# A change to a kernel

A Trainium2 kernel in raw Bass. Each change is traced through the code before it is run; then its result is given, and at the end why.

## The inputs

From the reference program:

~~~python
D_MODEL = 1024
BATCH = 1
SEQ = 256
DEPTH = 2
N_MIXERS = 2
N_HGRN_LAYERS = (DEPTH + 1) // 2
N_DSA_LAYERS = DEPTH // 2
HGRN_EXPAND = 128
HGRN_HEADS = D_MODEL // HGRN_EXPAND
HGRN_DK = HGRN_EXPAND
HGRN_DV = D_MODEL // HGRN_HEADS
HGRN_CHUNK = 32
ATT_HEADS = 16
ATT_HEAD_DIM = D_MODEL // ATT_HEADS
ATT_KV_HEADS = 2
ATT_GROUP = ATT_HEADS // ATT_KV_HEADS
IDX_HEADS = 8
IDX_HEAD_DIM = 64
TOPK_MAX = 256
Q_BLOCK = 128
DSA_SPLITS = (ATT_HEADS * ATT_HEAD_DIM, ATT_KV_HEADS * ATT_HEAD_DIM, ATT_KV_HEADS * ATT_HEAD_DIM,
              IDX_HEADS * IDX_HEAD_DIM, IDX_HEAD_DIM, IDX_HEADS)
DSA_IN_WIDTH = sum(DSA_SPLITS)
REL_BUCKETS = 32
REL_MAX_DIST = 128
D_FF = 2816
CONV_WIDTH = 3
EPS = 1e-6
NEG_BIG = -1e30
TINY = 1e-30
N_EVEN = (DEPTH + 1) // 2
N_ODD = DEPTH // 2
N_NORMS = 6
D_FF_2 = ((8 * D_MODEL // 3 + 127) // 128) * 128
FFN_RES = 0.5
SB_HEADS = 8
SB_HEAD_DIM = 64
SB_WIDTH = SB_HEADS * SB_HEAD_DIM
SB_BLOCK = 128
CONV_CH = D_MODEL // 2
def setup_inputs(seed=0):
    out = dict(first_inputs(seed))
    for name, value in second_inputs(seed + 1).items():
        if name != "x":
            out[name + "_2"] = value
    return out
def setup_inputs(seed=0):
    import zlib
    import numpy as np
    out = dict(_drawn_inputs(seed))
    spreads = {}
    factors = {'gla_b_gate_2': 8.0}
    for name, (base, spread) in spreads.items():
        noise = np.random.default_rng([zlib.crc32(name.encode()), seed]).standard_normal(out[name].shape)
        drawn = base * np.exp(spread * noise) if base else spread * noise
        out[name] = __import__('jax').numpy.asarray(drawn.astype(out[name].dtype))
    for name, factor in factors.items():
        out[name] = (out[name] * factor).astype(out[name].dtype)
    return out
~~~

## The kernel

This version passes the check below. Parts that the changes do not touch are left out, as marked.

~~~python
from contextlib import ExitStack
import math
import numpy as np
import concourse.bass as bass
from concourse import mybir
F32 = mybir.dt.float32
F32R = mybir.dt.float32r
BF16 = mybir.dt.bfloat16
U8 = mybir.dt.uint8
ALU = mybir.AluOpType
ACT = mybir.ActivationFunctionType
AX_X = mybir.AxisListType.X
P = 128
D = 1024
SEQ = 256
NTB = SEQ // P
NK = D // P
# ... lines 18 to 26 left out
HG_HEADS = 8
# ... lines 28 to 38 left out
Z_BANK = (0, 1, 2, 3, 2, 3, 4, 6)
TAPS_AHEAD, TAPS_BETWEEN = 64, 8
BUCKETS = 32
MAX_DIST = 128
LEVELS = [1, 2, 4, 8, 16, 32, 64]
DISTS = 3 * P
BIAS_ROWS = 16
WARM_HEADS = 3
EACH = [slice(c, c + 1, 1) for c in range(NK)]
PAIRS = [slice(c, c + 2, 1) for c in range(0, NK, 2)]
HYB_IN = ((2, 6), (3, 8), (2, 0), (3, 2), (0, 7), (1, 9), (2, 1), (3, 3))
GLA_REST = (0, 1, 2, 3)
FIRST_BANK = 2
DSA_QUERIES, DSA_KEYS = ((0, 0), (1, 1), (3, 2), (0, 3)), 2
CROSS_BANK = {HG_HEADS: 4, GLA_HEADS: 5}
WIDE = 2 * SLAB
HALF_K = NK // 2
HGRN_PAIRS = ((0, 1), (2, 3), (0, 1), (2, 3))
GLA_PAIRS = ((3, 0), (1, 2), (3, 0))
NEXT_PIECES = (2, 2, 1, 2, 1)
HGRN_OUT, DSA_OUT, HYB_OUT, GLA_OUT = (2, 3, 0, 1), (0, 1, 2, 3), (0, 1, 2, 3), (1, 2, 3, 0)
# ... lines 60 to 66 stand in the diff
    row, col = i[:, None], i[None, :]
    c[:, IDENT:IDENT + P] = np.eye(P)
    c[:, CAUSAL:CAUSAL + P] = np.where(col > row, NEG_BIG, 0.0)
    c[:, STRICT:STRICT + P] = np.where(row >= col, -2.0 ** 100, 0.0)
    c[:, TRI:TRI + P] = np.where(row >= col, -1.0, 0.0)
    c[:, ONES:ONES + P] = -1.0
    dist = np.maximum(255 - np.arange(DISTS), 0)
    exact = BUCKETS // 2
    far = np.maximum(dist, exact).astype(np.float32)
    large = exact + (np.log(far / np.float32(exact)) / np.float32(math.log(MAX_DIST / exact))
                     * np.float32(BUCKETS - exact)).astype(np.int32)
    bucket = np.where(dist < exact, dist, np.minimum(large, BUCKETS - 1))
    c[bucket, ONEHOT + np.arange(DISTS)] = 1.0
    masks = np.zeros((P, len(LEVELS), P), np.float32)
    for n, m in enumerate(LEVELS):
        same = row // (2 * m) == col // (2 * m)
        masks[:, n] = same & (row // m % 2 == 0) & (col // m % 2 == 1)
    return c, masks
def group_of(groups, k):
    return next(n for n, g in enumerate(groups) if k in range(NK)[g])
class Tally:
# ... lines 88 to 99 left out
        self.dmas[slot] += 16 * dmas
        return u, self.dmas[slot]
    def skip(self, slot, n):
        self.uses[slot] += n
        self.dmas[slot] += 16 * n
def build(nc, A, out):
    with ExitStack() as ctx:
        def sb(name, shape, dt=F32):
            return ctx.enter_context(nc.sbuf_tensor(name, shape, dt))
        def sem(name):
            return ctx.enter_context(nc.semaphore(name))
        raw = [sb(f"raw{s}", [P, 2048]) for s in range(RING)]
        w_hi = [sb(f"w_hi{s}", [P, 2048], F32R) for s in range(RING)]
        w_lo = [sb(f"w_lo{s}", [P, 2048], F32R) for s in range(RING)]
        h = sb("h", [P, NTB, D])
        x_pair = sb("x_pair", [P, NK, 2, SEQ], F32R)
        x_hi, x_lo = x_pair[:, :, 0, :], x_pair[:, :, 1, :]
        xn = sb("xn", [P, NTB, D])
        g_hi = sb("g_hi", [P, 2, SEQ], F32R)
        g_lo = sb("g_lo", [P, 2, SEQ], F32R)
        const = sb("const", [P, CONST_COLS])
# ... lines 121 to 131 stand in the diff
        ssq_eps = small[:, 112:114]
        std = small[:, 4:6]
        rstd = small[:, 6:8]
        eps_col = small[:, 152:153]
        head_ssq = small[:, 8:24]
        head_std = small[:, 40:56]
        head_rstd = small[:, 56:72]
        lb = small[:, 72:80]
        one_minus_lb = small[:, 80:88]
        lb_a = small[:, 88:96]
        lb_b = small[:, 96:104]
        top8 = small[:, 104:112]
        ln_stats = small[:, 128:140]
        ln_mv = small[:, 140:144]
        ln_std = small[:, 144:146]
        ln_rstd = small[:, 146:148]
        def words(a, n):
            return arena[:, a:a + n]
        proj = words(0, 16 * 512).rearrange("p (s n) -> p s n", n=512)
        ff_c = words(0, 1024).rearrange("p (b g t) -> p b g t", b=2, g=2)
        ff_s = words(1024, 512).rearrange("p (b t) -> p b t", b=2)
# ... lines 153 to 173 left out
        ]:
            row_of[name] = n_rows
            done, n = 0, src.shape[0]
# ... lines 177 to 196 left out
        zeros_set, first_in, rows_in, tables_in = sem("zeros_set"), sem("first_in"), sem("rows_in"), sem("tables_in")
# ... lines 198 to 273 left out
        def dsa_views():
            return dict(
# ... lines 276 to 281 left out
                score=words(5120, 512).rearrange("p (b s) -> p b s", b=2), rest=words(5632, SEQ),
# ... lines 283 to 295 left out
        def halves(t, m):
            v = t.rearrange("p (n two m) -> p n two m", two=2, m=m)
# ... lines 298 to 303 left out
        def turned_chunks(tb, g, base=4):
# ... lines 305 to 308 left out
        def v_of(la, tb, hd, dv):
            c = hd * dv
            return la["v"][:, c // SLAB, tb * SLAB + c % SLAB:tb * SLAB + c % SLAB + dv]
        @block.sync
        def _(sp):
            ring = Uses()
            def load(slot, pieces):
                u, _ = ring.take(slot, len(pieces))
# ... lines 317 to 337 left out
            def load_out(w, slots, order):
                for s in order:
                    load(s, [(raw_rows(s), row_slab(w, slots.index(s) * SLAB))])
# ... lines 341 to 386 left out
            sp.dma_start(const[:, CAUSAL:ZEROS], A["shape_const"][:, CAUSAL:ZEROS]).then_inc(tables_in, 16)
# ... lines 388 to 393 left out
            load_out(hgrn_out, HGRN_OUT, range(RING))
# ... lines 395 to 422 left out
            load_out(gla_out, GLA_OUT, GLA_OUT)
# ... lines 424 to 427 left out
            sp.wait_ge(stored, 16 * NTB)
        @block.gpsimd
        def _(pool):
            ring = Uses()
            def low(slot, u):
                pool.wait_ge(hi_done[slot], u + 1)
                pool.tensor_tensor(w_lo[slot][:, :], raw[slot][:, :], w_hi[slot][:, :].bitcast(F32), ALU.subtract)\
                    .then_inc(slab_ready[slot], 1)
            def low_one(slot):
                u, _ = ring.take(slot)
                low(slot, u)
            def low_four(n):
                with pool.Fori(0, n) as i:
                    for s in range(RING):
                        low(s, i + ring.uses[s])
                for s in range(RING):
                    ring.skip(s, n)
            def ffn_elsewhere(f):
                a, b, c, d = FFN_SLOTS[f]
                ring.skip(a, NF)
                ring.skip(b, 2)
# ... lines 449 to 455 stand in the diff
            ffn_elsewhere(0)
            for s, n in enumerate((3, 2, 2, 2)):
                ring.skip(s, n)
            pool.wait_ge(bias_in, 16 * (P // BIAS_ROWS))
            dsa = dsa_views()
            for tb in range(NTB):
                pool.wait_ge(at_mask, tb + 1)
                if tb:
                    pool.wait_ge(at_bias, 4)
                for g in range(0, ATT_HEADS, 4):
                    S = (tb + 1) * P
                    dst = bias_x[:, g:g + 4, :] if tb else dsa["bias_0"][:, g:g + 4, :]
                    pool.tensor_tensor(dst, bias_x[:, g:g + 4, SEQ - S:SEQ],
                                       dsa["mask"][:, tb, 0:S].unsqueeze(1).broadcast_to([P, 4, S]), ALU.add).then_inc(at_bias, 1)
            for s in (1, 2, 3, 0):
                low_one(s)
            ffn_elsewhere(1)
            ffn_elsewhere(2)
            for s in range(RING):
                ring.skip(s, 1)
# ... lines 476 to 481 left out
        def _(act):
# ... lines 483 to 559 left out
            def split_block(tb, groups, gains, base=4, at={}):
                before = want(turned, NK // 2) - NK // 2
                for g, gain in zip(groups, gains):
# ... lines 563 to 566 left out
            def split_normed(tb, name, i, at={}):
                split_block(tb, EACH, [col(name, i * NK + c) for c in range(NK)], 4, at)
# ... lines 569 to 692 left out
            def columns(a, z, times):
                act.wait_ge(rows_turned, times)
                act.activation(cols[:, a:z], ps[:, 0:2, :].rearrange("p b n -> p (b n)")[:, a:z], ACT.Copy).then_inc(cols_ready, 1)
            columns(0, n_first, 1)
# ... lines 697 to 699 left out
            for g in PAIRS:
# ... lines 701 to 705 left out
            def linear_attention(H, values, gates, groups, gains):
                for pair, j in values:
                    high_one(pair[0])
                    evacuate_pair(pair, la["v"][:, j:j + 2, :])
                    high_one(pair[1])
                gate = la["gate"].rearrange("p (s n) -> p s n", n=512)
                for pair, j in gates:
                    high_one(pair[0])
                    evacuate_pair(pair, gate[:, j:j + 2, :], ACT.Silu)
                    high_one(pair[1])
                preload(ACT.Sqrt)
                for tb in range(NTB):
                    act.wait_ge(la_out, want(la_out))
                    act.activation(la["sq"][tb], ps[:, 2 * tb:2 * tb + 2, :].rearrange("p b n -> p (b n)"), ACT.Square)\
                        .then_inc(la_sq, 1)
                    act.wait_ge(la_ssq, want(la_ssq))
                    act.activation(head_std[:, tb * H:tb * H + H], head_ssq[:, tb * H:tb * H + H], ACT.Sqrt, scale=H / D,
                                   bias=eps_col).then_inc(la_std, 1)
                for tb in range(NTB):
                    split_block(tb, groups, gains)
# ... lines 726 to 732 left out
            columns(n_first, n_rows, 2)
# ... lines 734 to 737 left out
            act.dma_start(bias_dram, bias_vec[0:ATT_HEADS, :].unsqueeze(1).broadcast_to([ATT_HEADS, BIAS_ROWS, DISTS]))\
# ... lines 739 to 742 left out
            two = list(zip(HGRN_PAIRS, (0, 2)))
            linear_attention(HG_HEADS, two, two, PAIRS, [col("hgrn_gate_norm")] * 4)
            def fetch_gain(src):
                act.dma_start(gain_row, src.unsqueeze(0).broadcast_to([P, D])).then_inc(gain_in, 16)
            def normed_ffn(f, norm, updates, conv=False, f_conv=0, after_out=True, last=None, half=False, gain=None, first=True):
                a, b_, c_, _ = FFN_SLOTS[f]
# ... lines 749 to 751 left out
                if after_out and first:
# ... lines 753 to 810 left out
            def exps(n):
                S = (n // ATT_HEADS + 1) * P
# ... lines 813 to 822 left out
            for tb in range(NTB):
                split_block(tb, PAIRS, [1.0] * 4, HEADS_BANK[tb])
# ... lines 825 to 836 left out
            for l in range(2):
# ... lines 838 to 919 left out
                else:
# ... lines 921 to 942 left out
                    linear_attention(GLA_HEADS, [(GLA_PAIRS[0], 2)], [(GLA_PAIRS[1], 0), (GLA_PAIRS[2], 2)], EACH,
                                     [col("gla_norm_g_2", c % 2) for c in range(NK)])
                out_last = (HYB_OUT, GLA_OUT)[l][RING - 1]
                normed_ffn(3 + 2 * l, ("norm_g_2", l * 6 + 4), updates + 1, last=out_last, gain=A["norm_g_2"][l, 5],
                           first=l == 1)
# ... lines 948 to 955 left out
        def _(dve):
# ... lines 957 to 990 left out
            def split_block(tb, groups, gains, base=4, at={}):
                for g, gain in zip(groups, gains):
# ... lines 993 to 998 left out
            def split_normed(tb, name, i, at={}):
                split_block(tb, EACH, [col(name, i * NK + c) for c in range(NK)], 4, at)
# ... lines 1001 to 1065 left out
            def low_one(slot):
                u, _ = lows.take(slot)
# ... lines 1068 to 1070 left out
            def low_part(slot, part):
                at = slice(0, 1280) if part == 0 else slice(1280, 2048)
                if part == 0:
                    u, _ = lows.take(slot)
# ... lines 1075 to 1081 left out
            def residual_ffn(f, norm, out_slots, normed=False, first=True):
                a, b_, _, _ = FFN_SLOTS[f]
# ... lines 1084 to 1094 left out
                if first:
# ... lines 1096 to 1246 left out
            def linear_attention(la, H, dv, groups, gains, value_lows, elsewhere, low_after, last_lows=()):
                q, k, qt, f = la["q"], la["k"], la["qt"], la["f"]
                scores = la["scores"]
                W = H // 2 * SEQ
# ... lines 1251 to 1253 left out
                def decay(n, g):
                    if n == 0:
                        return group(f, g)
                    at = sum(H * SEQ >> j for j in range(1, n)) + g * (W >> n)
# ... lines 1258 to 1260 left out
                def masked(n, g):
                    m = LEVELS[n]
                    mask = level_mask[:, n, :].rearrange("p (n two m) -> p n two m", two=2, m=m)[:, :, 1, :]
                    mask = mask.unsqueeze(1).broadcast_to([P, H, P // (2 * m), m])
                    at = scores[:, g * H * P:(g + 1) * H * P]\
                        .rearrange("p (b n two m) -> p b n two m", b=H, two=2, m=m)[:, :, :, 1, :]
                    src = ps[:, 2 * (n % 2) + g, 0:H * 64].rearrange("p (b n m) -> p b n m", b=H, m=m)
                    dve.wait_ge(la_scores, want(la_scores))
                    dve.copy_predicated(at, mask, src).then_inc(la_masked, 1)
                def next_level(n, g):
# ... lines 1271 to 1274 left out
                    pair = decay(n, g).rearrange("p (n two) -> p n two", two=2)
                    lower, upper = pair[:, :, 0], pair[:, :, 1]
                    if n < len(LEVELS) - 1:
                        k_lo, q_up = halves(group(k, g), m)[0], halves(group(qt, g), m)[1]
                        to = [P, W // (2 * m), m]
                        by_lo, by_up = lower.unsqueeze(2).broadcast_to(to), upper.unsqueeze(2).broadcast_to(to)
                    else:
                        def block(t, tb, half):
                            return group(t, g).rearrange("p (h b two m) -> p h b two m", b=NTB, two=2, m=m)[:, :, tb, half, :]
                        def of_block(d, tb):
                            return d.rearrange("p (h b) -> p h b", b=NTB)[:, :, tb].unsqueeze(2).broadcast_to([P, H // 2, m])
# ... lines 1286 to 1293 left out
                for g in range(2):
                    dve.wait_ge(la_factors, base + g + 1)
                    near = la["near"][:, g * H * 64:g * H * 64 + H * 64].rearrange("p (n m) -> p n m", m=1)
# ... lines 1297 to 1301 left out
                for n in range(H // 2):
                    dve.wait_ge(la_scores, want(la_scores))
                    dve.tensor_tensor(by_head(scores, n), by_head(flat(n), 0),
                                      ident.unsqueeze(1).broadcast_to([P, 4, P]), ALU.mult).then_inc(la_masked, 1)
                dve.wait_ge(la_masked, want(la_masked, H // 2))
# ... lines 1307 to 1314 left out
                dve.wait_ge(la_scores, want(la_scores, H // 4))
                dve.tensor_copy(la["cross"][:, 0:H * P], flat(CROSS_BANK[H], H // 4)).then_inc(la_cross, 1)
                gate = la["gate"].rearrange("p (s n) -> p s n", n=512)
                for tb in range(NTB):
                    a, z = tb * H, tb * H + H
                    dve.wait_ge(la_sq, want(la_sq))
                    dve.tensor_reduce(head_ssq[:, a:z], la["sq"][tb].rearrange("p (h d) -> p h d", d=dv), AX_X, ALU.add)\
# ... lines 1322 to 1327 left out
                    else:
                        split_block(0, groups, gains)
                    for hd in range(H):
                        c = hd * dv
                        ins = dve.scalar_tensor_tensor(
                            xn[:, tb, c:c + dv], ps[:, 2 * tb + c // 512, c % 512:c % 512 + dv], head_rstd[:, a + hd:a + hd + 1],
                            gate[:, c // SLAB, tb * SLAB + c % SLAB:tb * SLAB + c % SLAB + dv], ALU.mult, ALU.mult)
                        if hd % (H // 2) == H // 2 - 1:
# ... lines 1336 to 1338 left out
                split_block(1, groups, gains)
# ... lines 1340 to 1358 left out
            for g in PAIRS:
# ... lines 1360 to 1379 left out
            for hd in range(HG_HEADS):
# ... lines 1381 to 1384 left out
            for hd in range(HG_HEADS):
# ... lines 1386 to 1397 left out
            linear_attention(la, HG_HEADS, P, PAIRS, [col("hgrn_gate_norm")] * 4, [3], [0] * RING,
                             {1: (0,), 2: (1,), 4: (2,), 6: (3,), 8: (0,), 10: (1,), 12: (2,), 13: (3,)})
            out_used()
            residual_ffn(0, ("ffn_norm", 0), HGRN_OUT)
# ... lines 1402 to 1424 left out
            for tb in range(NTB):
                S = (tb + 1) * P
# ... lines 1427 to 1439 left out
            for tb in range(NTB):
                S = (tb + 1) * P
                score = dsa["score"][:, tb, 0:S]
                diag = dsa["score"][:, tb, S - P:S]
                link(dve.tensor_tensor(diag, diag, const[:, CAUSAL:CAUSAL + P], ALU.add))
                rest, src = dsa["rest"][:, 0:S], score
                for _ in range(TOP_K // 8):
                    link(dve.max(top8, src))
                    link(dve.match_replace(rest, top8, src, TAKEN))
                    src = rest
                mask = dsa["mask"][:, tb, 0:S]
                link(dve.tensor_scalar(mask, rest, TAKEN, -NEG_BIG, ALU.is_gt, ALU.mult))
                diag = dsa["mask"][:, tb, S - P:S]
                dve.tensor_tensor(diag, diag, const[:, CAUSAL:CAUSAL + P], ALU.subtract).then_inc(at_mask, 1)
            UNITS = NTB * ATT_HEADS
            def logits(n):
                tb, hd = divmod(n, ATT_HEADS)
                S = (tb + 1) * P
# ... lines 1458 to 1466 left out
            def copy_turned(pair):
                S = (pair // (ATT_HEADS // 2) + 1) * P
# ... lines 1469 to 1472 left out
            def normalise(tb):
# ... lines 1474 to 1477 left out
                for half in range(2):
                    inv = dsa["att_inv"][:, a + 8 * half:a + 8 * half + 8].unsqueeze(2).broadcast_to([P, 8, 64])
# ... lines 1480 to 1489 left out
            split_block(0, PAIRS, [1.0] * 4, HEADS_BANK[0])
            normalise(1)
            lows_elsewhere([1, 1, 1, 1])
            split_block(1, PAIRS, [1.0] * 4, HEADS_BANK[1])
# ... lines 1494 to 1509 left out
            for l in range(2):
                ffn(False, 0, 2 + 2 * l)
                after_ffn(2 + 2 * l, ("norm_g_2", l * 6 + 2), True, 2 if l == 0 else None)
                if l == 0:
# ... lines 1514 to 1531 left out
                    def convolve(n):
                        for _ in range(n):
# ... lines 1534 to 1611 left out
                else:
# ... lines 1613 to 1637 left out
                    linear_attention(la, GLA_HEADS, SLAB, EACH, [col("gla_norm_g_2", c % 2) for c in range(NK)], [], [0] * RING,
                                     {1: (2,), 5: (3,), 7: (0,), 9: (1,), 13: (2, 3)}, (0,))
                out_used()
                residual_ffn(3 + 2 * l, ("norm_g_2", l * 6 + 4), (HYB_OUT, GLA_OUT)[l], True, l == 1)
# ... lines 1642 to 1650 left out
        def _(pe):
            used, made, want = [0] * RING, [0] * RING, Tally()
            def three(out_ap, a, b, start, stop):
                (a_hi, a_lo), (b_hi, b_lo) = a, b
                pe.matmul(out_ap, a_hi, b_hi, start=start, stop=False, skip_group_check=True)
                pe.matmul(out_ap, a_hi, b_lo, start=False, stop=False, skip_group_check=True)
                return pe.matmul(out_ap, a_lo, b_hi, start=False, stop=stop, skip_group_check=True)
# ... lines 1658 to 1702 left out
                    if k == turn_at:
                        turn_block(1)
                    ins = three(ps[:, bank, :], acts(k, tb * P, P), weights(s, kk * WIDE, WIDE), k == 0, k == NK - 1)
                return ins
            def token_part(pair, part, tb, fresh=None, banks=None, turn_at=None):
                s = pair[part]
                if tb == 0:
                    pe.wait_ge(slab_ready[s], used[s] + 2)
                    if part == 0:
                        for q in pair:
                            pe.wait_ge(proj_free[q], made[q] + 1)
                    used[s] += 1
                    made[s] += 1
                ins = tokens_wide(s, 4 + pair[tb] if banks is None else banks[tb], tb, part, fresh, turn_at)
                if tb == NTB - 1:
                    ins.then_inc(slab_used[s], 1)
            def all_copied():
                for s in range(RING):
                    pe.wait_ge(proj_free[s], made[s] + 1)
            def x_new(n=NK):
                return want(x_ready, n) - n
# ... lines 1724 to 1732 stand in the diff
                        pe.wait_ge(xn_ready, want(xn_ready))
                    at = tb * SEQ + c % 2 * P
                    ins = pe.transpose(ps[:, base + c // 2, at:at + P], xn[:, tb, c * P:c * P + P], ident)
                    if c % 2 == 1:
                        ins.then_inc(turned, 1)
            def project_block(slots, need, tb, ks, at={}, begin=0, end=NK - 1):
                for k in ks:
                    s, kk = slots[k // 2], k % 2
                    if (tb, k) in at:
                        at[tb, k]()
                    if tb == 0 and kk == 0:
                        pe.wait_ge(slab_ready[s], used[s] + 2)
                    pe.wait_ge(x_ready, need(tb, k))
                    for half in range(2):
                        ins = three(ps[:, 2 * tb + half, :], acts(k, tb * P, P), weights(s, kk * D + half * 512, 512),
                                    k == begin, k == end)
                        if k == end and half == 0:
                            ins.then_inc(y_half, 1)
                    if tb == 0 and k == end:
                        ins.then_inc(half_done, 1)
                    if tb == NTB - 1 and kk == 1:
                        ins.then_inc(slab_used[s], 1)
            def project_out(slots, need, at={}, ks=range(NK)):
                for tb in range(NTB):
                    project_block(slots, need, tb, ks, at)
                for s in slots[ks.start // 2:ks.stop // 2]:
                    used[s] += 1
# ... lines 1760 to 1769 stand in the diff
                a, b_, c_, d = FFN_SLOTS[f]
                q0, s0, conv = f * NF, sums_before(f), f < 2
                x0, x1 = x_new(), x_new()
                def turn_tokens(tb):
                    pe.wait_ge(tok_copied, 2 * f + tb + 1)
                    for b in range(2):
                        for g in range(2):
                            c = g * SLAB + b * P
                            ins = pe.transpose(ps[:, 4 + b, g * SEQ + tb * P:g * SEQ + tb * P + P], ff_tok[:, tb, c:c + P], ident)
                        if tb == NTB - 1:
                            ins.then_inc(tok_turned, 1)
                def up_one(after_first):
                    pe.wait_ge(slab_ready[c_], used[c_] + 2)
                    for b in range(2):
                        ins = features(c_, 6 + b, b * P, P, 0)
                        if b == 0:
                            after_first()
                    ins.then_inc(slab_used[c_], 1)
                    pe.wait_ge(slab_ready[d], used[d] + 2)
                    features(d, 6, 0, P, SEQ).then_inc(up_half, 1)
                    features(d, 7, P, P, SEQ).then_inc(slab_used[d], 1)
                def high_sums(s, bank, a):
                    for k in range(NK):
                        at = k * SLAB + a
                        pe.matmul(ps[:, bank, :], w_hi[s][:, at:at + P], x_pair[:, k, :, :].rearrange("p x t -> p (x t)"),
                                  start=k == 0, stop=False, skip_group_check=True)
                def low_sums(s, bank, a):
                    for k in range(NK):
                        at = k * SLAB + a
                        ins = pe.matmul(ps[:, bank, 0:SEQ], w_lo[s][:, at:at + P], x_hi[:, k, :], start=False, stop=k == NK - 1,
                                        skip_group_check=True)
# ... lines 1801 to 1822 left out
                def down_part(s, tb, b, half, last, first=False):
                    hi, lo = (x_hi, x_lo) if last else (g_hi, g_lo)
                    g = (hi[:, b, tb * P:tb * P + P], lo[:, b, tb * P:tb * P + P])
                    return three(ps[:, 2 * tb + half, :], g, weights(s, b * D + half * 512, 512), first and b == 0,
                                 last and b == 1)
                def down(i, first=False):
                    pe.wait_ge(slab_ready[a], i + (used[a] + 3))
                    pe.wait_ge(g_ready, i * 2 + (2 * q0 + 2))
                    for tb in range(NTB):
                        for b in range(2):
                            for half in range(2):
                                ins = down_part(a, tb, b, half, False, first)
# ... lines 1835 to 1858 left out
                    for b in range(2):
                        ins = down_part(a, tb, b, half, False)
                    return ins
                for tb in range(NTB):
                    if tb == 0:
                        earlier(0, 0)
                        earlier(0, 1)
                    if tb == (0 if conv else 1):
                        earlier(1, 0)
                    if tb == 1:
                        earlier(1, 1).then_inc(slab_used[a], 1)
                    for b in range(2):
                        pe.wait_ge(g_ready, 2 * q0 + 2 * (NF - 1) + b + 1)
                        ins = down_part(b_, tb, b, 0, True)
                    ins.then_inc(y_half, 1)
                    if tb == NTB - 1:
                        before_end()
                    for b in range(2):
                        ins = down_part(b_, tb, b, 1, True)
                    ins.then_inc(half_done if tb == 0 else slab_used[b_], 1)
                used[a] += NF
# ... lines 1880 to 1886 stand in the diff
                        token_part(*rest.pop(0))
                def full_scores(n, bank, k, q):
                    ins = pe.matmul(ps[:, bank + n // 4, n % 4 * P:n % 4 * P + P], k, q, start=True, stop=True, skip_group_check=True)
                    if n % 4 == 3:
                        ins.then_inc(la_scores, 1)
                for _ in range(first):
                    between()
                for s in range(RING):
                    if s != later:
                        pe.wait_ge(proj_free[s], copied[s] + 1)
                pe.wait_ge(la_k, 1)
                for n in range(2 * H):
                    if later is not None and n == H:
                        pe.wait_ge(proj_free[later], copied[later] + 1)
                    full_scores(n, 0, la["k"][:, n * P:n * P + P], la["q"][:, n * P:n * P + P])
                factors, masked = want(la_factors, 0), want(la_masked, 0)
                products = want(la_products, 2) - 2
                for n, m in enumerate(LEVELS):
                    for g in range(2):
                        between()
                        pe.wait_ge(la_masked, masked + H // 2 + max(2 * (n - 2) + g + 1, 0))
                        if n == 0:
                            pe.wait_ge(la_products, products + g + 1)
                            pe.matmul(ps[:, g, 0:H * 64], const[:, ONES:ONES + P], la["near"][:, g * H * 64:g * H * 64 + H * 64],
                                      start=True, stop=True, skip_group_check=True).then_inc(la_scores, 1)
                            continue
                        pe.wait_ge(la_factors, factors + 2 * n + g + 1)
                        for i in range(H):
                            at = (g * H + i) * P
                            span = max(2 * m, 32)
                            keys, queries = span - m, span // 2
                            for b in range(P // span):
                                a, c = at + b * span, i * 64 + b * queries
                                q_up = halves(la["qt"][:, a:a + span], m)[1]
                                ins = pe.matmul(ps[b * span:b * span + keys, 2 * (n % 2) + g, c:c + queries]
                                                .rearrange("p (n m) -> p n m", m=m),
                                                la["k"][:, a:a + keys], q_up, start=True, stop=True, skip_group_check=True)
                        ins.then_inc(la_scores, 1)
                def outputs(tb, within):
                    for hd in range(H):
                        c = hd * dv
                        o = ps[:, 2 * tb + c // 512, c % 512:c % 512 + dv]
                        n = 2 * hd + tb
                        if within:
                            ins = pe.matmul(o, la["scores"][:, n * P:n * P + P], v_of(la, tb, hd, dv),
                                            start=c % 512 == 0, stop=tb == 0,
                                            skip_group_check=True)
                        else:
                            ins = pe.matmul(o, la["cross"][:, hd * P:hd * P + P], v_of(la, 0, hd, dv), start=False, stop=True,
# ... lines 1936 to 1942 stand in the diff
                    pe.wait_ge(proj_free[CROSS_BANK[H] - 4 + s], made[CROSS_BANK[H] - 4 + s] + 1)
                pe.wait_ge(la_factors, want(la_factors, 2 + 2 * len(LEVELS)))
                for hd in range(H):
                    a = hd * SEQ
                    full_scores(hd, CROSS_BANK[H], la["k"][:, a:a + P], la["qt"][:, a + P:a + SEQ])
                outputs(1, True)
                pe.wait_ge(la_cross, want(la_cross))
                outputs(1, False).then_inc(la_out, 1)
                all_copied()
                keep_warm(WARM_HEADS)
            def turn_rows(n):
                for t in range(-(-n // P)):
                    k = min(P, n - t * P)
                    ins = pe.transpose(ps[:, t // 4, t % 4 * P:t % 4 * P + k], rows[0:k, t, :], ident[0:k, 0:k])
                ins.then_inc(rows_turned, 1)
            pe.wait_ge(zeros_set, 1)
            pe.wait_ge(first_in, 2 * 16)
            turn_rows(n_first)
            keep_warm(3)
            turn_block(0)
            turn_block(1)
            pe.wait_ge(raw_full[0], 16)
            used[0] += 1
            made[0] += 1
            for b in range(2):
                for k in range(NK):
                    pe.wait_ge(x_whole, k + 1)
                    at = k * SLAB + b * P
                    ins = pe.matmul(ps[:, FIRST_BANK, b * SEQ:b * SEQ + SEQ], raw[0][:, at:at + P], first_x[:, k, :],
                                    start=k == 0, stop=k == NK - 1, skip_group_check=True)
            ins.then_inc(slab_used[0], 1)
            x_split(len(PAIRS))
            for s in range(1, RING):
                project(feature_slab, s)
            pe.wait_ge(proj_free[0], made[0] + 1)
            pe.wait_ge(rows_in, 16 * (len(row_src) - 1))
            pe.wait_ge(cols_ready, 1)
            turn_rows(n_rows)
            pe.wait_ge(tables_in, 3 * 16)
            pe.matmul(ps[0:ATT_HEADS, 2, 0:DISTS], rel_bias_sb[0:BUCKETS, :], const[0:BUCKETS, ONEHOT:ONEHOT + DISTS],
# ... lines 1983 to 1990 stand in the diff
            tokens(0, 0, 0, IDX_HEADS + P, 0, [0], x0)
            turn_block(1)
            tokens(0, 0, 0, IDX_HEADS + P, 0, [1], x1).then_inc(slab_used[0], 1)
            begin(1)
            features(1, 1, 0, P, 0).then_inc(slab_used[1], 1)
            for s in (2, 3):
                project(feature_slab, s)
            dsa = dsa_views()
            def index_dots(pair):
                tb = min(pair, 1)
                S = (tb + 1) * P
                per = 512 // S
                if pair == 2:
                    pe.wait_ge(ix_relu, 2)
                for i in range(per):
                    for odd in range(2):
                        hd = (max(pair - 1, 0) * per + i) * 2 + odd
                        ins = pe.matmul(ps[:, 2 * pair % 4 + odd, i * S:i * S + S],
                                        dsa["qi"][odd * 64:odd * 64 + 64, hd // 2, tb * P:tb * P + P],
                                        dsa["ki"][odd * 64:odd * 64 + 64, 0:S], start=True, stop=True, skip_group_check=True)
                        if i == per - 1:
# ... lines 2012 to 2028 left out
            def queries_keys(pair):
                tb, c = divmod(pair, PAIRS_IN_BLOCK)
                S = (tb + 1) * P
                if pair >= 2:
                    pe.wait_ge(at_max, 2 * (pair - 1))
                for j in range(2):
                    rows_of = slice(64 * j, 64 * j + 64)
                    ins = pe.matmul(ps[:, AT_BANKS[pair % 2][j], 0:S], dsa["q"][rows_of, c, tb * P:tb * P + P],
                                    dsa["k"][rows_of, c // (PAIRS_IN_BLOCK // 2), j, 0:S], start=True, stop=True,
                                    skip_group_check=True)
# ... lines 2039 to 2049 left out
            def values(pair):
# ... lines 2051 to 2057 left out
                for j in range(2):
                    hd = 2 * c + j
                    o = ps[:, 4 + hd // 8, hd % 8 * 64:hd % 8 * 64 + 64]
                    for sb_ in range(tb + 1):
                        at = (j * (tb + 1) + sb_) * P
                        ins = pe.matmul(o, dsa["pt"][:, pair % 2, at:at + P], dsa["v"][:, sb_, kv:kv + 64],
                                        start=sb_ == 0, stop=sb_ == tb, skip_group_check=True)
# ... lines 2065 to 2080 left out
            base = x_new(2 * len(PAIRS))
            def heads_split(tb, k):
                return base + tb * len(PAIRS) + k // 2 + 1
            def turn_second_block():
                pe.wait_ge(xn_ready, turned_blocks + 4)
                turn_after(1, base + len(PAIRS))
            project_block(DSA_OUT, heads_split, 0, (2, 3, 4, 5, 6, 7, 0, 1), {(0, 6): turn_second_block}, 2, 1)
            project_block(DSA_OUT, heads_split, 1, range(NK), {(1, 5): lambda: turn_after(0, base + 2 * len(PAIRS))})
# ... lines 2089 to 2093 left out
            for l in range(2):
                turn_block(0)
                if l == 0:
# ... lines 2097 to 2110 left out
                    def stick_logits(pair):
# ... lines 2112 to 2119 left out
                        for q, k, bank in zip(queries, keys, banks):
                            pe.matmul(bank[:, 0:SEQ], k[:, 0:P], q, start=True, stop=False, skip_group_check=True)
                        for q, k, bank in zip(queries, keys, banks):
                            pe.matmul(bank[:, SEQ:SEQ + P], k[:, P:SEQ], q[:, P:SEQ], start=False, stop=False, skip_group_check=True)
                        for bank in banks:
                            diagonal = bank.rearrange("p (b t) -> p b t", b=2)[:, :, 0:P]
                            pe.matmul(diagonal, as_bf16(IDENT, P), as_bf16(STRICT, P).unsqueeze(1).broadcast_to([P, 2, P]),
                                      start=False, stop=False, skip_group_check=True).then_inc(sb_z, 1)
                    def stick_rest(hd):
                        pe.wait_ge(sb_sp, hd + 1)
                        bank, sp_ = ps[:, Z_BANK[hd], :], hyb["sp"][:, hd % 4, :]
                        tri, minus = const[:, TRI:TRI + P], const[:, ONES:ONES + P]
                        pe.matmul(bank[:, 0:SEQ], tri, sp_[:, 0:SEQ], start=False, stop=False, skip_group_check=True)
                        pe.matmul(bank[:, P:SEQ], minus, sp_[:, SEQ:3 * P], start=False, stop=False, skip_group_check=True)
                        pe.matmul(bank[:, SEQ:3 * P], tri, sp_[:, SEQ:3 * P], start=False, stop=True, skip_group_check=True)\
                            .then_inc(sb_rest, 1)
                    def stick_values(pair):
# ... lines 2137 to 2141 left out
                        for hd in both:
                            pe.matmul(out_of(hd), v_of(hyb, 0, hd, 64), hyb["w"][:, hd % 4, 0:SEQ], start=True, stop=False,
                                      skip_group_check=True)
                        for hd in both:
                            pe.matmul(out_of(hd)[:, P:SEQ], v_of(hyb, 1, hd, 64), hyb["w"][:, hd % 4, SEQ:3 * P], start=False,
                                      stop=True, skip_group_check=True).then_inc(sb_pv, 1)
# ... lines 2148 to 2171 left out
                    all_copied()
                    stick_logits(2)
                    stick_logits(3)
                    base = x_new(6)
                    def attended_out(tb, half):
                        project_block(HYB_OUT, lambda tb, k: base + k // 2 + 1, tb, range(2 * half, 2 * half + 2))
                    attended_out(0, 0)
                    heads(stick_rest, 2)
                    heads(stick_rest, 3)
                    stick_values(2)
                    stick_values(3)
                    attended_out(1, 0)
                    conv_turned()
                    attended_out(0, 1)
                    attended_out(1, 1)
                    for s in HYB_OUT[:2]:
                        used[s] += 1
                    pe.wait_ge(cv_norm, NTB)
                    for c in range(4):
                        for tb in range(NTB):
                            at = c % 2 * SEQ + tb * P
# ... lines 2193 to 2199 stand in the diff
                    la = gla_views()
                    x0, x1 = x_new(), x_new()
                    for part in range(2):
                        token_part((0, 1), part, 0, x0, (0, 1), NK - 1)
                    for part in range(2):
                        token_part((0, 1), part, 1, x1, (0, 1))
                    pe.wait_ge(slab_ready[2], used[2] + 2)
                    features(2, 2, 0, GATE_RANK, 0).then_inc(slab_used[2], 1)
                    used[2] += 1
                    project(feature_slab, 3)
                    pe.wait_ge(gate_in, 16)
                    pe.wait_ge(gate_rank, 1)
                    for c in range(4):
                        ins = pe.matmul(ps[:, 2 + c // 2, c % 2 * SEQ:c % 2 * SEQ + SEQ], w_gate[0:GATE_RANK, c * P:c * P + P],
                                        la["rank"], start=True, stop=True, skip_group_check=True)
                    ins.then_inc(gate_mm, 1)
# ... lines 2216 to 2224 stand in the diff
                    ffn(4, True)
_INS = ["x", "attn_norm", "ffn_norm", "hgrn_w_in", "hgrn_w_out", "hgrn_gate_norm", "hgrn_lower_bounds", "dsa_w_in",
        "dsa_w_out", "rel_bias", "ffn_w_up", "ffn_conv_w", "ffn_conv_b", "ffn_w_down", "final_norm", "norm_g_2",
        "ffn1_w_in_2", "ffn1_w_out_2", "ffn2_w_in_2", "ffn2_w_out_2", "hyb_w_in_2", "hyb_w_out_2", "conv_dw_w_2",
        "conv_dw_b_2", "conv_ln_g_2", "conv_ln_b_2", "gla_w_in_2", "gla_w_gate_2", "gla_b_gate_2", "gla_norm_g_2",
        "gla_w_out_2"]
def kernel(**inputs):
    import concourse.bacc as bacc
    from concourse.bass_utils import run_bass_kernel_spmd as run
    nc = bacc.Bacc("TRN2", target_bir_lowering=False, num_devices=1)
    shape_const, level_masks = shape_constants()
    arrays = {name: np.ascontiguousarray(inputs[name]) for name in _INS}
    arrays["shape_const"] = shape_const
    arrays["level_masks"] = level_masks
    A = {name: nc.dram_tensor("in_" + name, a.shape, mybir.dt.from_np(a.dtype), kind="ExternalInput").ap()
         for name, a in arrays.items()}
    out = nc.dram_tensor("out_0", (1, SEQ, D), F32, kind="ExternalOutput").ap()
    build(nc, A, out)
    r = run(nc, [{"in_" + name: a for name, a in arrays.items()}], core_ids=[0])
    return r.results[0]["out_0"]
~~~

## The check

Each version is built for the chip and then run in the instruction-level simulator with its race detector on. The run must end, and the outputs must be finite and agree with the reference within bounds. A version can fail by a data race, a semaphore race, a deadlock, NaN or inf, wrong values, a read of memory that it has not written, or a refusal by the build. The simulator fills memory that was never written with NaN and refuses most reads of bytes that still belong to an earlier tile. The race detector takes semaphore waits and drains, with what follows from them, as order. Queue order serves between TensorE's matmuls and transposes, except in the row-tile case below; on another engine it does not order a compute instruction's write after an earlier compute instruction's read, whatever the distance. It also counts as data races, when nothing orders them, two engines on one PSUM bank and 32-partition quadrant, reads included; two matmuls from different row tiles of one tiling mode into one bank and quadrant; and two Pool instructions in which different Q7 cores both read or both write the same 16 partitions, the cores being counted from each operand's start partition. A wait on an engine's compute instruction covers its earlier compute instructions. Most reads of SBUF or PSUM bytes last written under another tensor's name are refused, padding included.

## Change 1, to the kernel above

~~~diff
--- before.py
+++ after.py
@@ -60,7 +60,8 @@
 FFN_SLOTS = [(2, 3, 0, 1), (0, 1, 2, 3), (2, 3, 0, 1), (0, 1, 2, 3), (2, 3, 0, 1), (1, 2, 3, 0)]
 AT_BANKS, HEADS_BANK, TURNED_BANK = ((0, 1), (2, 3)), (0, 4), 6
 IDENT, CAUSAL, STRICT, TRI, ONES, ONEHOT, ZEROS = 0, 128, 256, 384, 512, 640, 1024
-CONST_COLS = ZEROS + 512
+CONST_COLS = ZEROS
+WARM_WORDS = 960
 def shape_constants():
     c = np.zeros((P, ZEROS), np.float32)
     i = np.arange(P)
@@ -121,11 +122,11 @@
         level_mask = sb("level_mask", [P, len(LEVELS), P], U8)
         cols = sb("cols", [P, 640])
         small = sb("small", [P, 160])
+        rounded_zeros = sb("rounded_zeros", [P, WARM_WORDS], F32R)
         arena = sb("arena", [P, 16384])
         ps = ctx.enter_context(nc.psum_tensor("ps", [P, 8, 512], F32))
         bias_dram = nc.dram_tensor("bias_rows", (ATT_HEADS, BIAS_ROWS, DISTS), F32, kind="Internal").ap()
         ident = const[:, IDENT:IDENT + P]
-        zeros = const[:, ZEROS:ZEROS + 512]
         def as_bf16(at, n):
             return const[:, at:at + n].bitcast(BF16).rearrange("p (n two) -> p n two", two=2)[:, :, 1]
         ssq = small[:, 0:4]
@@ -449,7 +450,7 @@
                 ring.skip(c, NF - 1)
                 ring.skip(d, NF - 1)
             pool.memset(eps_col, EPS).then_inc(eps_set, 1)
-            pool.memset(zeros, 0.0).then_inc(zeros_set, 1)
+            pool.memset(rounded_zeros[:, :].bitcast(F32), 0.0).then_inc(zeros_set, 1)
             ring.skip(0, 4)
             for s in range(1, RING):
                 ring.skip(s, 5)
@@ -1724,9 +1725,18 @@
             def x_split(n=NK):
                 pe.wait_ge(x_ready, want(x_ready, n))
             def keep_warm(n, bank=7):
-                z = zeros.bitcast(BF16)
+                z = rounded_zeros[:, 0:512].bitcast(BF16)
                 for _ in range(n):
                     pe.matmul(ps[:, bank, :], z[:, 0:P], z[:, 0:512], start=True, stop=True, skip_group_check=True)
+            warm = rounded_zeros
+            whole, square = warm[:, 0:512], warm[:, 0:P]
+            every_other = warm[:, 0:960].rearrange("p (n two) -> p n two", two=2)[:, :, 0]
+            one_word = warm[:, 0:1].broadcast_to([P, 512])
+            two_runs = warm[:, 0:960].rearrange("p (b n) -> p b n", n=480)[:, :, 0:SEQ]
+            def warm_with(n, bank, stationary, moving, columns=512, start=True):
+                for _ in range(n):
+                    pe.matmul(ps[0:stationary.shape[1], bank, 0:columns], stationary, moving, start=start, stop=True,
+                              skip_group_check=True)
             def turn_block(tb, base=4):
                 for c in range(NK):
                     if c % 4 == 0:
@@ -1760,10 +1770,10 @@
             def turn_after(tb, split):
                 pe.wait_ge(x_ready, split)
                 turn_block(tb)
-            def project_out_turned(slots, groups, warm):
+            def project_out_turned(slots, groups, dummies):
                 base = [x_new(len(groups)), x_new(len(groups)), x_new(0)]
                 turn_block(0)
-                keep_warm(warm, 0)
+                dummies()
                 project_out(slots, lambda tb, k: base[tb] + group_of(groups, k) + 1,
                             {(0, 4): lambda: turn_after(1, base[1]), (1, 5): lambda: turn_after(0, base[2])})
             def ffn(f, late=False, before_end=lambda: None):
@@ -1880,7 +1890,7 @@
                 used[b_] += 2
                 used[c_] += NF - 1
                 used[d] += NF - 1
-            def linear_attention(la, H, dv, rest, first, later=None):
+            def linear_attention(la, H, dv, rest, first, dummies, later=None):
                 copied = list(made)
                 def between():
                     if rest:
@@ -1936,7 +1946,7 @@
                                             skip_group_check=True)
                     return ins
                 pe.wait_ge(proj_free[3], made[3] + 1)
-                keep_warm(8)
+                dummies()
                 pe.wait_ge(la_masked, want(la_masked, H // 2 + 2 * len(LEVELS)))
                 outputs(0, True).then_inc(la_out, 1)
                 for s in range(H // 4):
@@ -1983,8 +1993,15 @@
                       start=True, stop=True).then_inc(bias_vec_done, 1)
             project_four(feature_slab, 1)
             la = hgrn_views()
-            linear_attention(la, HG_HEADS, P, [(pair, part, tb) for pair in HGRN_PAIRS for part in range(2) for tb in range(NTB)], 2)
-            project_out_turned(HGRN_OUT, PAIRS, 7)
+            def hgrn_before_values():
+                warm_with(4, 7, square, whole)
+                warm_with(4, 7, square, whole[:, 0:384], 384)
+            def hgrn_before_output():
+                warm_with(4, 0, square, every_other, 480)
+                warm_with(3, 0, square[:, 0:16], whole)
+            linear_attention(la, HG_HEADS, P, [(pair, part, tb) for pair in HGRN_PAIRS for part in range(2) for tb in range(NTB)], 2,
+                             hgrn_before_values)
+            project_out_turned(HGRN_OUT, PAIRS, hgrn_before_output)
             ffn(0, False, lambda: turn_block(0))
             x0, x1 = x_new(), x_new()
             begin(0)
@@ -2193,7 +2210,8 @@
                             ins = pe.transpose(ps[:, 6 + c // 2, at:at + P], xn[:, tb, c * P:c * P + P], ident)
                         if c % 2 == 1:
                             ins.then_inc(cv_back, 1)
-                    keep_warm(8, 4)
+                    warm_with(4, 4, square, one_word)
+                    warm_with(4, 4, rounded_zeros[:, 0:512].bitcast(BF16)[:, 0:P], rounded_zeros[:, 0:512].bitcast(BF16)[:, 0:512], start=False)
                     project_out(HYB_OUT, lambda tb, k: base + k - 1, ks=range(4, NK))
                     turn_after(0, base + 6)
                 else:
@@ -2216,9 +2234,15 @@
                     for s in range(RING - 1):
                         project(feature_slab, s)
                     pe.wait_ge(gate_x, 1)
+                    def gla_before_values():
+                        warm_with(4, 7, square, two_runs)
+                        warm_with(4, 7, square, warm[:, 1:513])
+                    def gla_before_output():
+                        warm_with(4, 0, square[0:64, :], whole[0:64, :])
+                        warm_with(5, 0, square, whole[:, 0:320], 320)
                     linear_attention(la, GLA_HEADS, SLAB, [(pair, part, tb) for pair in GLA_PAIRS for part in range(2) for tb in range(NTB)], 0,
-                                     2)
-                    project_out_turned(GLA_OUT, EACH, 9)
+                                     gla_before_values, 2)
+                    project_out_turned(GLA_OUT, EACH, gla_before_output)
                 ffn(3 + 2 * l, l == 0)
                 if l == 0:
                     turn_block(0)
~~~

### Trace

1. The diff in order.
   - `CONST_COLS` falls from 1536 to 1024 words, and `WARM_WORDS = 960` appears.
   - A new SBUF tensor `rounded_zeros` [128, 960] F32R is placed before `arena`; the view `zeros` goes.
   - The Pool memset now targets `rounded_zeros` through an F32 view, with the same `zeros_set` increment.
   - `keep_warm` takes its BF16 view from `rounded_zeros[:, 0:512]`; new views and `warm_with` follow.
   - `project_out_turned` and `linear_attention` take a callable `dummies`.
   - HGRN: 8 dummies in bank 7, then 7 in bank 0.
   - HYB: 8 dummies in bank 4, the last 4 with `start=False`.
   - GLA: 8 dummies in bank 7, then 9 in bank 0.

2. Does SBUF still hold everything? In bytes per partition: `raw`, `w_hi` and `w_lo`, 12 × 8192 = 98304 (the four-slot lists such as `HGRN_OUT` go with RING = 4). Then `h` 8192, `x_pair` 8 × 2 × 256 × 4 = 16384, `xn` 8192, `g_hi` and `g_lo` 4096, `const` 4096, `level_mask` 896, `cols` 2560, `small` 640, `rounded_zeros` 3840, `arena` 65536. The sum is 212736. The Trainium skill's SBUF page gives about 208 KiB usable, 212992 bytes. That leaves 256 bytes. The earlier sum was 210944, so growth is 1792. The printed allocations fit; whether the left-out setup lines allocate more cannot be seen.

3. Does anything still read the removed columns of `const`? The load `const[:, CAUSAL:ZEROS]` ends at column 1024. `ONEHOT:ONEHOT + DISTS` is 640 to 1024. `STRICT`, `TRI` and `ONES` end by 640, and `shape_constants` already built an array of `ZEROS` columns. The only printed reader of `zeros` was `keep_warm`, now redirected. Uses in left-out lines are not visible.

4. Who writes the new operands, and before which read? `pool.memset(rounded_zeros[:, :].bitcast(F32), 0.0).then_inc(zeros_set, 1)` writes all 960 words under that tensor's name. PE starts with `pe.wait_ge(zeros_set, 1)` before `keep_warm(3)`, and every `warm_with` is later in PE's stream. No later writer of this tensor is printed, so no reuse hazard arises.

5. View bounds. `whole` reads words 0 to 511, and `square` 0 to 127. `every_other` is 480 elements from 0 to 958. `two_runs` covers 0 to 255 and 480 to 735, 512 in all. `warm[:, 1:513]` ends at word 512. `one_word` repeats word 0 512 times; it is an input, so repetition causes no double write. Word 1 starts at byte 4, a multiple of the element size. The BF16 view of 512 words has 1024 elements, of which 512 are read. All bytes are zeros from step 4.

6. Shapes in `warm_with`: output partitions come from `stationary.shape[1]`.
   - `square`: 128 by 512, and 128 by 384 with `whole[:, 0:384]`.
   - `every_other`: 480 moving columns and output 0:480.
   - `square[:, 0:16]`: 16 output partitions by 512.
   - `square[0:64, :]` with `whole[0:64, :]`: contraction 64 on both, output 128 by 512.
   - `whole[:, 0:320]`: 320 columns.
   Each output starts at word 0 and is at most 512 fp32, one bank. The dtypes agree within each call: F32R with F32R, BF16 with BF16.

7. Is an F32R operand with step 2, step 0, two runs or an odd word start legal? The printed projections already feed F32R stationary and moving operands, contiguous or in 256-word runs. The Trainium skill gives element alignment for starts and says every later dimension is an element step along the partition. It states no unit-step rule for a float32r moving operand. All inner counts are even: 512, 480, 256, 384, 320. A builder rule outside those statements, or one on the F32 memset as producer of an F32R operand, stays a risk. Zero is exact in any rounding, so values are not in question.

8. Bank 7 in `linear_attention`: first trip is HGRN after `pe.wait_ge(proj_free[3], made[3] + 1)`. Slot 3 uses bank 4 + 3 = 7, so its evacuation is waited for immediately before `dummies()`. The GLA call passes the same wait. `outputs(0, True)` writes banks 0 and 1, and the cross scores go to bank 4 or 5. The next printed bank-7 user is `keep_warm`, starting with `start=True`.

9. Bank 0 in `project_out_turned`: the dummies replace `keep_warm(warm, 0)` after `turn_block(0)`. That block waits on `xn_ready` at c = 0 and 4, the normalised head outputs that consumed banks 0 and 1 of block 0. Both `xn_ready` waits thus precede the first dummy; the output reads of block 0 are done. The real projection's k = 0 matmul has `start=True` over 512 columns of each bank. It clears the bits and overwrites columns 480 to 511, which the short dummies left alone.

10. Could the narrow shapes conflict by row tile? The 64-row matmul starts at partition 0, following 128-row ones; no second row tile of the 64-row mode writes bank 0 here. The 16-column one has contraction 128, hence no split rows. The Trainium skill says matmuls start and complete in program order, so the overwriting is ordered.

11. Bank 4 in HYB: four `one_word` products with `start=True` write zeros over 128 × 512 and set all bits. Four BF16 products with `start=False` then add zero times zero over exactly those elements. There is no unset bit and no stale partial. `project_out(HYB_OUT, ..., ks=range(4, NK))` continues accumulation in banks 0 to 3, which bank 4's `first_mm` does not clear, since the zero region is one bank. `turn_after` transposes into bank 4 later.

12. Calls and counts. The HGRN call passes `2, hgrn_before_values`, with `later` defaulting to None; the GLA call passes `0, gla_before_values, 2`, so `later` is 2. `dummies()` in both functions is callable, and renaming the parameter keeps `warm` visible as the tensor. `warm_with` adds no increments; no `Tally` or `used` entry moves.

13. Forecast. The printed code shows no race, count error or uninitialised read. The riskiest new access is the F32R moving operand with unusual steps (`every_other`, `one_word`), whose bytes the whole-tensor memset and `zeros_set` wait cover. The remaining doubts are build refusals: an unstated F32R pattern or producer rule, and the 256 bytes of slack. A pass is the likelier result.

Verdict before the run: it passes the check (chance of passing: 64 in 100).

### Result

The version passed the check. It also gave the right result on a Trainium2 chip.

## Why change 1 passed

A near version was refused by the build:

~~~text
AssertionError: ran out of SBUF while allocating tensor arena (dt.float32[128, 16384]); need 65536B, have 63328B (base=166016, top=229344)
  line 2267, in kernel: build(nc, A, out)
  line 125, in build: arena = sb("arena", [P, 16384])
  line 108, in sb: return ctx.enter_context(nc.sbuf_tensor(name, shape, dt))
~~~

From that version to this one (the hunks that bear on the fault; 5 others are left out):

~~~diff
--- before.py
+++ after.py
@@ -61,5 +61,6 @@
 AT_BANKS, HEADS_BANK, TURNED_BANK = ((0, 1), (2, 3)), (0, 4), 6
 IDENT, CAUSAL, STRICT, TRI, ONES, ONEHOT, ZEROS = 0, 128, 256, 384, 512, 640, 1024
-CONST_COLS = ZEROS + 512
+CONST_COLS = ZEROS
+WARM_WORDS = 960
 def shape_constants():
     c = np.zeros((P, ZEROS), np.float32)
@@ -122,10 +123,9 @@
         cols = sb("cols", [P, 640])
         small = sb("small", [P, 160])
-        rounded_zeros = sb("rounded_zeros", [P, 1024], F32R)
+        rounded_zeros = sb("rounded_zeros", [P, WARM_WORDS], F32R)
         arena = sb("arena", [P, 16384])
         ps = ctx.enter_context(nc.psum_tensor("ps", [P, 8, 512], F32))
         bias_dram = nc.dram_tensor("bias_rows", (ATT_HEADS, BIAS_ROWS, DISTS), F32, kind="Internal").ap()
         ident = const[:, IDENT:IDENT + P]
-        zeros = const[:, ZEROS:ZEROS + 512]
         def as_bf16(at, n):
             return const[:, at:at + n].bitcast(BF16).rearrange("p (n two) -> p n two", two=2)[:, :, 1]
~~~

The easiest thing to break was SBUF space. The near version kept `CONST_COLS = ZEROS + 512` beside `rounded_zeros` of 1024 words. Its message gives base 166016 and top 229344, so 63328 bytes remained where `arena` needs 65536, a shortfall of 2208.

The passing version sets `CONST_COLS = ZEROS`, saving 512 words or 2048 bytes, and `WARM_WORDS = 960`, saving 64 words or 256 bytes. Together that is 2304 bytes. By this arithmetic the base becomes 163712, 65632 bytes remain, and 96 are spare. Neither saving alone suffices.

The smaller `const` is safe in the printed code: the tables end at column 1024, the load stops at `ZEROS`, and `keep_warm` reads `rounded_zeros`. The smaller tensor still holds its views: `every_other` ends at word 958 and `two_runs` at 735.

The memset covers all 960 words under the tensor's own name, and PE starts with `pe.wait_ge(zeros_set, 1)`. The deciding rule, that every allocation must fit below top, comes from the message; the sizes come from the code. The Trainium skill's 208 KiB is approximate.

The trace in hindsight. The forecast was right. Step 2 decided it by adding the allocations to 212736 bytes. Its words "That leaves 256 bytes" are false: the message's base and top, less the 2304 bytes saved, leave 96. The skill's rounded 212992 was taken as exact.

Step 11 closed accumulation but did not name what orders earlier readers of bank 4. The result settles step 7's doubt: the build accepted the stepped, repeated, two-run and odd-start F32R operands and the F32 memset behind them. It also settles step 13's doubt about slack, whose figure of 256 bytes repeats step 2's error. Steps 2 and 3 rightly said that the left-out lines could not be seen.

To carry over. When a change adds an on-chip tensor near the SBUF limit, add every allocation in bytes and treat the documented usable size as approximate. When another tensor shrinks to make room, check its remaining readers and the last word of each new view.
